# A change to a kernel

A Trainium2 kernel in raw Bass. Each change is traced through the code before it is run; then its result is given, and at the end why.

## The inputs

From the reference program:

~~~python
D_MODEL = 1024
BATCH = 1
SEQ = 256
DEPTH = 2
GRID_W = 64
CTX_LEN = 256
BRANCH_WIDTH = D_MODEL // 2
N_BRANCH = 3
HEAD_DIM = 64
NA_HEADS = BRANCH_WIDTH // HEAD_DIM
NA_KH_MAX = 8
NA_KW = 16
ROPE_THETA = 10000.0
NEG_INF = -1e30
POOL_WINDOWS = (2, 4, 8, 16)
POOL_GROUPS = len(POOL_WINDOWS)
POOL_GROUP_DIM = BRANCH_WIDTH // POOL_GROUPS
HY_ORDER = 2
HY_SHORT = 3
HY_EMB_DIM = 33
HY_FILTER_HIDDEN = 64
HY_MIN_DECAY = math.log(1e-2) / 0.3
HY_MAX_DECAY = math.log(1e-2) / 1.5
N_EXPERTS = 16
N_GROUPS = 4
EXPERTS_PER_GROUP = N_EXPERTS // N_GROUPS
TOP_K = 2
EXPERT_FF = D_MODEL // 2
N_MOD = 6
RMS_EPS = 1e-6
POOL_OFF = 3 * BRANCH_WIDTH
HY_OFF = POOL_OFF + BRANCH_WIDTH
GATE_OFF = HY_OFF + (HY_ORDER + 1) * BRANCH_WIDTH
IN_WIDTH = GATE_OFF + N_BRANCH * D_MODEL
kernel_name = 'hybrid_natten_pool_hyena_moe_dit'
~~~

The reference program's inputs, by name, type and shape:

~~~text
x: float32 [1, 256, 1024]
c: float32 [1, 1024]
ctx: float32 [1, 256, 1024]
c_ctx: float32 [1024]
norm1_g: float32 [2, 1024]
norm2_g: float32 [2, 1024]
w_mod: float32 [2, 1024, 6144]
b_mod: float32 [2, 6144]
w_in: float32 [2, 1024, 6656]
rpb: float32 [2, 8, 15, 31]
pool_w: float32 [2, 4, 128, 128]
pool_scale: float32 [2, 512]
hy_short_w: float32 [2, 3, 1536]
hy_short_b: float32 [2, 1536]
hy_w1: float32 [2, 33, 64]
hy_b1: float32 [2, 64]
hy_freq: float32 [2, 64]
hy_w2: float32 [2, 64, 64]
hy_b2: float32 [2, 64]
hy_w3: float32 [2, 64, 2048]
hy_skip: float32 [2, 2, 512]
w_branch: float32 [2, 3, 512, 1024]
w_out: float32 [2, 1024, 1024]
w_router: float32 [1024, 16]
router_bias: float32 [16]
w_gate_e: float32 [2, 16, 1024, 512]
w_up_e: float32 [2, 16, 1024, 512]
w_down_e: float32 [2, 16, 512, 1024]
final_g: float32 [1024]
~~~

## The kernel

This version passes the check below. Parts that the changes do not touch are left out, as marked.

~~~python
from contextlib import ExitStack
import concourse.bass as bass
from concourse import mybir
P = 128
D = 1024
DK = D // P
SEQ = 256
CTX = 256
NT = SEQ + CTX
DEPTH = 2
BW = D // 2
BK = BW // P
# ... lines 13 to 20 left out
MOD_T = N_MOD * DK
# ... lines 22 to 34 left out
RS = 3
RW = 2048
WS = 4
AHEAD = 2
MOD_C = 24
IN_C = 14
MERGE_C = 18
OUT_C = 4
# ... lines 43 to 47 left out
HALVES = 2 * (IN_C + 2 * MERGE_C // 3 + OUT_C)
C_G1, C_G2, C_BMOD = 0, 8, 16
C_PS = C_BMOD + MOD_T
C_TAP = C_PS + BK
# ... lines 52 to 54 left out
C_N = C_FILT + 3
IN_ORDER = [8, 9, 10, 11, 12, 13, 6, 7, 0, 1, 2, 3, 4, 5]
# ... lines 57 to 62 stand in the diff
TWO_PI = 6.283185307179586
def build(nc, a, out):
    ctx = ExitStack()
    with ctx:
        def sb(name, shape, dt=F32):
            return ctx.enter_context(nc.sbuf_tensor(name, shape, dt))
        def sem(name):
            return ctx.enter_context(nc.semaphore(name))
        def sems(name, n=DEPTH):
            return [sem(f"{name}{i}") for i in range(n)]
        def both(name):
            return [sem(name)] * DEPTH
        def tcols(l):
            return NT if l == 0 else SEQ
        def streams(l):
            return 2 if l == 0 else 1
# ... lines 79 to 83 left out
        ring_r = nc.alloc_sbuf_tensor_at("ring_parts", [P, RS, RW], F32R, offset=ring_at)
# ... lines 85 to 98 left out
        ident, perm, tri, ones = (square[:, i, :] for i in range(4))
# ... lines 100 to 117 left out
        mix = sb("mix", [P, MIX])
        mix_b = nc.alloc_sbuf_tensor_at("mix_halves", [P, 2 * MIX], BF16, offset=mix_at)
        mix_r = nc.alloc_sbuf_tensor_at("mix_parts", [P, MIX], F32R, offset=mix_at)
        def area(o, n):
            assert o + n <= MIX
            return mix[:, o:o + n]
        ys = area(0, 6144).rearrange("p (n c t) -> p n c t", n=3, c=BK)
        qT = ys[:, 0]
        ys_pool = ys[:, 1]
# ... lines 127 to 132 left out
        ys_hi = [mix_r[:, 10240:10240 + 12 * t].rearrange("p (n c t) -> p n c t", n=3, c=BK) for t in (NT, SEQ)]
        ys_lo = mix_r[:, 0:6144].rearrange("p (n c t) -> p n c t", n=3, c=BK)
        wb_hi = mix_r[:, 20480:22528]
        ctx_in, ctx_hi, ctx_lo = (v[:, :, SEQ:NT] for v in (xT, h_hi, h_lo))
        def in_context(l, at):
            return l == 1 and order[at][0] == "merge" and order[at][2] % 6 == 4
        mg_hi = [mix_r[:, 10240:10240 + 8 * t].rearrange("p (k t) -> p k t", k=DK) for t in (NT, SEQ)]
        mg_lo = mix_r[:, 0:4096].rearrange("p (k t) -> p k t", k=DK)
        merged = area(6144, 4096).rearrange("p (k t) -> p k t", k=DK)
# ... lines 142 to 148 stand in the diff
        def by_layer(name, n, rows=P):
            return [area(p[name], n)[0:rows] for p in places]
# ... lines 151 to 160 left out
        mrow = work[:, 3072:4096].rearrange("p (i c) -> p i c", i=2)
# ... lines 162 to 173 left out
        rtmp = area(16384, 512).rearrange("p (i t) -> p i t", i=2)
        rope = area(16896, 512).rearrange("p (i t) -> p i t", i=2)
# ... lines 176 to 181 left out
        gate_t = work[:, 0:1024].rearrange("p (i t) -> p i t", i=2)
# ... lines 183 to 191 left out
        share2 = area(5504, 16).rearrange("p (b x) -> p b x", x=2)
        share = area(5568, 8)
# ... lines 194 to 199 stand in the diff
        cnt_u, over_idx = counts[:, 0:1], counts[:, 1:2]
        wsel = sb("wsel", [P, 2, 4])
# ... lines 202 to 234 left out
        bank = [ctx.enter_context(nc.psum_tensor(f"bank{i}", [P, 512], F32)) for i in range(8)]
# ... lines 236 to 240 left out
        ring_used = sem("ring_used")
        w_h = sem("weight_half_leading")
        w_l = sem("weight_half_split")
        w_u = sem("weight_half_used")
# ... lines 245 to 253 left out
        m_ev = both("mod_rows_copied")
# ... lines 255 to 265 left out
        j_pe = sems("proj_products")
        j_c = both("conv_centre")
        j_d = sems("proj_taken_dve")
        j_a = both("proj_taken_act")
        pw_pe = both("pool_products")
        pw_a = both("pool_scaled")
# ... lines 272 to 292 left out
        g_yl = sem("branch_in_split")
        g_wc = sem("branch_weights_beside_ring")
        g_wh = sem("branch_weights_leading")
        g_wl = sem("branch_weights_split")
        g_pe = sems("merge_products")
        g_t = both("gate_tanh")
# ... lines 299 to 358 left out
        def mbank(i):
            return bank[5 + i % 2]
# ... lines 361 to 381 left out
        def merge_chunk(m):
            n, r = divmod(m, DK)
            return 6 * n + 3 * (r // 4) + 2 * (r % 4 // 2)
        order = [("mod", 0, k) for k in range(DK)]
        for l in range(DEPTH):
            order.append(("in", l, 0))
            for g in range(2 * IN_C - AHEAD):
                if g % 2 == 0:
# ... lines 390 to 405 stand in the diff
            n = (4, 8)[l]
            return i if s == 0 else n + (s - 1) * (n + n // 2) + i
# ... lines 408 to 411 left out
        def expert_chunk(l):
            pieces = {}
# ... lines 414 to 425 left out
        def full_at(idx):
            return 16 * (idx // RS + 1)
# ... lines 428 to 430 left out
        def _(sp):
# ... lines 432 to 449 left out
            def expert_load(l, c):
# ... lines 451 to 477 left out
                src = a[name][l, e].rearrange("(p k) n -> p (k n)", p=P)[:, h * 2048:(h + 1) * 2048]
                sp.dma_start(raw(l, c), src).then_inc(x_full[piece_sem(l, c)], 16)
            def filter_tables(l):
                if l == 0:
                    sp.dma_start(cc[:, 0, :], a["c_cols"]).then_inc(s_ldf[l], 16)
                    sp.dma_start(par[0][:], a["par0"]).then_inc(s_ldf[l], 16)
                for dst, src in ((fz[l], a["filter_in"]), (fw1[l], a["hy_w1"][l]), (fw2[l], a["hy_w2"][l])):
                    sp.dma_start(dst, src).then_inc(s_ldf[l], 16)
                if l == 0:
                    sp.dma_start(square[:], a["square"]).then_inc(s_ld, 16)
                    sp.dma_start(xT[:], a["x_cols"]).then_inc(s_ld, 16)
# ... lines 489 to 501 left out
            def mod_piece(p):
                if p:
                    sp.wait_ge(m_us, p)
                else:
# ... lines 506 to 513 stand in the diff
                for at in range(lo, before_experts[l]):
                    kind, ll, i = order[at]
                    if at == lo and l == 0:
                        filter_tables(l)
                    if at == lo + RS * (1 - l):
                        filter_transforms(l)
                    if at == at_of[("in", l, 1)]:
                        tables(l)
                    if kind == "mod":
                        k = 1
                        src = a["w_mod"][ll, i % DK * P:(i % DK + 1) * P, i // DK * RW:(i // DK + 1) * RW]
                        src = src.rearrange("p (k n) -> p k n", k=1)
                    else:
                        src, k = chunk_src(l, i + {"in": 0, "merge": IN_C, "out": IN_C + MERGE_C}[kind])
                    if kind == "merge" and in_context(l, at):
                        sp.wait_ge(ring_full[at % RS], full_at(at - RS))
                        if i < 6:
                            sp.wait_ge(n_x, 3 * DK)
                        else:
                            sp.wait_ge(ring_used, direct_to[at - 6])
                        for x in range(2):
                            sp.dma_start(ctx_in[:, 4 * x:4 * x + 4], src[:, :, x * SEQ:(x + 1) * SEQ]).then_inc(g_wc, 16)
                        sp.nop().then_inc(ring_full[at % RS], 16)
# ... lines 537 to 549 stand in the diff
                most = sp.value_load(cnt_u[0:1, 0:1], min_val=0, max_val=NT)
                sp.wait_ge(x_hd[l], 16 * l + 1)
                with sp.If(most > CAP[l]):
                    X = CAP[0] // CAP[l]
                    with sp.Fori(0, tcols(l) // CAP[l] - 1) as r:
                        with sp.Fori(0, E_N // X) as q:
# ... lines 556 to 573 left out
        def _(pool):
            for l in range(DEPTH):
                T = tcols(l)
                nt = T // P
                def trail(q, slot, x, raw):
                    pool.wait_ge(w_h, q + 1)
# ... lines 580 to 591 stand in the diff
                        pool.wait_ge(y_z[l], 2 * streams(l) * BK)
# ... lines 593 to 601 stand in the diff
                for m in range(AHEAD, DK):
                    trail(q0 + m0 + 3 * DK + m, m % WS, m % 2, at_of[("out", l, m // 2)] % RS)
# ... lines 604 to 610 left out
                def gather(e, dst, done):
                    pool.indirect_dma_start(
                        out=dst, out_offset=None, in_=h_rows[l][0:tcols(l), :],
                        in_offset=bass.IndirectOffsetOnAxis(ap=e, axis=0)).then_inc(done, 16)
# ... lines 615 to 671 left out
                with pool.Else():
                    if l == 0:
                        pool.nop().then_inc(z_r, 1)
# ... lines 675 to 677 left out
            for k in range(GAINS):
                pool.wait_ge(z_x[DEPTH - 1], 16 * (DEPTH - 1) + 2 * (k + 1))
                pool.tensor_scalar(gained[:, k, :], xT[:, k, 0:SEQ], fin_g[:, k:k + 1], None, ALU.mult).then_inc(n_x, 1)
        @block.tensor
        def _(pe):
            mm = nc.tensor.matmul
# ... lines 684 to 688 left out
            def norm_sum_added(inst, cols):
                pe.wait_ge(n_ad, inst // 2 + 1)
                mm(norm_bank(inst)[:, 0:cols], ones, nrm[:, 1, 0:cols], start=True, stop=True).then_inc(n_mm, 1)
            def mm3(dst, stat, mov, start, stop):
                first = mm(dst, stat[0], mov[0], start=start, stop=False)
                mm(dst, stat[1], mov[0], start=False, stop=False)
                return first, mm(dst, stat[0], mov[1], start=False, stop=stop)
# ... lines 696 to 702 stand in the diff
                if i == 2 and k == 0:
                    pe.wait_ge(m_tk[l], 3 * l + 1)
                if l:
                    pe.wait_ge(s_lds, transforms_to(0) + 16 * (DK * i + k + 1))
                    w = mod_next
                else:
                    at = at_of[("mod", l, DK * i + k)]
                    pe.wait_ge(ring_full[at % RS], full_at(at))
                    w = ring[:, at % RS]
                for c in range(4):
                    last = mm(mbank(i)[32 * c:32 * c + 32, :], csil[:, k, :], w[:, c * 512:(c + 1) * 512],
                              start=k == 0, stop=k == DK - 1)
                last.then_inc(m_us if l else ring_used, 1)
            def filter_in(l, i):
                if i == 0:
                    pe.wait_ge(s_ldf[l], 16 * (8 if l else 5))
                    mm(bank[2][0:HY_H, 0:SEQ], fw1[l], fz[l], start=True, stop=True).then_inc(f_p[l], 1)
                else:
                    pe.wait_ge(f_a[l], 6 * l + 1)
                    mm(bank[3][0:HY_H, 0:SEQ], fw2[l], fhid[l][1], start=True, stop=True).then_inc(f_p[l], 1)
# ... lines 723 to 777 left out
            for l in range(DEPTH):
                T = tcols(l)
                S = streams(l)
                q0 = l * HALVES
                def w_part(slot, k):
                    return w_hi[:, slot, k, :], w_lo[:, slot, k, :]
                def h_part(k, c0, c1):
                    return h_hi[:, k, c0:c1], h_lo[:, k, c0:c1]
                if l:
                    for k in range(DK):
# ... lines 788 to 805 stand in the diff
                        first, last = mm3(bank[6 + j % 2][:, 0:256].rearrange("p (x n) -> p x n", x=2),
# ... lines 807 to 823 stand in the diff
                        pe.wait_ge(f_d[l], 10 * l + 10)
                    elif g >= 2:
# ... lines 826 to 828 left out
                    proj_tile(g)
                    if g == 1:
                        spectra_a(l, 1)
                    elif g == 2:
                        spectra_b(l, 1)
                    if l == 0 and g in MOD_AFTER:
                        i, k = divmod(2 * MOD_AFTER[g], DK)
                        for h in range(2):
                            mod(l, 1 + i, k + h)
# ... lines 838 to 844 stand in the diff
                       ).then_inc(pw_pe[l], 1)
                pe.wait_ge(pw_a[l], 4 * l + BK)
                n = 0
                for o in range(HY_O):
                    for s in range(S):
# ... lines 850 to 852 left out
                        for j in range(2):
# ... lines 854 to 866 stand in the diff
                                for f in range(2):
                                    last = mm(bank[4 + c // 2][:, c % 2 * SEQ + i * P:c % 2 * SEQ + (i + 1) * P],
# ... lines 869 to 878 stand in the diff
                        if u >= 2:
# ... lines 880 to 888 stand in the diff
                def scores(v):
# ... lines 890 to 894 left out
                    if s == 0:
                        for h, rows in enumerate(halves):
                            mm(b[h][:, 0:SEQ], qrot[rows, c, x * P:(x + 1) * P], krot[rows, c, :], start=True, stop=True)
                    for h, rows in enumerate(halves):
                        mm(b[h][:, SEQ:NT] if s == 0 else b[h][:, 0:SEQ], qT[rows, c, s * SEQ + x * P:s * SEQ + (x + 1) * P],
                           kT[rows, c, SEQ:NT], start=True, stop=True).then_inc(a_sc[l], 1)
# ... lines 901 to 923 left out
                for v in range(U + 1):
                    if v + 2 < U:
                        scores(v + 2)
                    if v < U:
# ... lines 928 to 975 stand in the diff
                    if m >= 2:
# ... lines 977 to 979 left out
                    for k in range(DK):
                        if m == 0:
                            pe.wait_ge(h_l, 2 * DK * l + DK + k + 1)
                        first, last = mm3(bank[m % 2][:, 0:T], w_part(m % WS, k), (mg_hi[l][:, k, 0:T], mg_lo[:, k, 0:T]),
                                          k == 0, k == DK - 1)
                        if k == 0 and m:
                            first.then_inc(w_u, 1)
# ... lines 987 to 993 stand in the diff
                norm_sum_added(2 * l + 1, T)
                nt = T // P
                pe.wait_ge(q_io[l], 32 * (l + 1))
                for k in range(DK):
# ... lines 998 to 1000 left out
                    last = mm(bank[7][0:E_N, 0:T], wrt[:, k, :], hTs[2 * l + 1][:, k, 0:T], start=k == 0, stop=k == DK - 1)
# ... lines 1002 to 1275 left out
        def _(act):
# ... lines 1277 to 1312 left out
            def lead_h(inst, k):
                act.wait_ge(n_h, inst * DK + k + 1)
                act.wait_ge(n_c[0], inst * DK + k + 1)
                A(h_hi[:, k, :], hTs[inst][:, k, :], ACT.Copy).then_inc(h_h, 1)
# ... lines 1317 to 1319 left out
            def mod_rows(l, i):
                if l:
# ... lines 1322 to 1328 stand in the diff
                    act.wait_ge(m_co[l], 3 * l + 1)
                A(mrow[:, i % 2, :], mbank(i)[:, :], ACT.Copy).then_inc(m_ev[l], 1)
# ... lines 1331 to 1333 left out
            def spectrum_a(l, o):
                act.wait_ge(f_p[l], 8 * l + 4 + 3 * o)
                A(spec[:, o, 0, :], bank[2][:, :], ACT.Copy)
                A(spec[:, o, 1, :], bank[3][:, :], ACT.Copy).then_inc(f_a[l], 1)
            def spectrum_b(l, o):
                act.wait_ge(f_p[l], 8 * l + 5 + 3 * o)
                A(spec[:, o, 2, :], bank[2][:, :], ACT.Copy).then_inc(act_c, 1)
                A(spec[:, o, 3, :], bank[3][:, :], ACT.Copy)
                act.wait_ge(act_c, 2 * l + o + 1)
                A(spec[0:1, o, 2, :], bank[4][0:1, :], ACT.Copy).then_inc(f_a[l], 1)
            act.wait_ge(s_ldf[0], 16 * 5)
            A(cc[:, 1, :], cc[:, 0, :], ACT.Exp, scale=-1.0).then_inc(s_c, 1)
# ... lines 1346 to 1355 left out
            for l in range(DEPTH):
                T = tcols(l)
                S = streams(l)
                pc = par[l]
                q0 = l * HALVES
                def lead(q, slot, x, raw, full):
                    act.wait_ge(ring_full[raw], full)
                    if not isinstance(q, int) or q >= WS:
                        act.wait_ge(w_u, q - (WS - 1))
                    A(w_hi[:, slot], rview(raw, 8)[:, :, x * P:(x + 1) * P], ACT.Copy).then_inc(w_h, 1)
                def lead_in(q):
                    at = half_at(l, q)
                    lead(q0 + q, q % WS, q % 2, at % RS, full_at(at))
# ... lines 1369 to 1376 left out
                for g in range(12):
                    lead_in(g + AHEAD)
                    act.wait_ge(j_pe[l], g + 1)
# ... lines 1380 to 1382 left out
                    A(dst, bank[g % 2][:, 0:T], ACT.Identity, scale=pc[:, C_TAP + 12 + g:C_TAP + 13 + g],
                      bias=pc[:, C_SB + g:C_SB + g + 1]).then_inc(j_c[l], 1)
                    if g == 1:
                        spectrum_a(l, 1)
                    elif g == 2:
                        spectrum_b(l, 1)
                    if l == 0 and g in (7, 11):
                        mod_rows(l, g // 7 if g == 7 else 2)
                for g in range(12, 16):
                    lead_in(g + AHEAD)
                for c in range(BK):
                    act.wait_ge(pw_pe[l], 4 * l + c + 1)
                    A(ys_pool[:, c, 0:T], bank[c][:, 0:T], ACT.Copy, scale=pc[:, C_PS + c:C_PS + c + 1]
                      ).then_inc(pw_a[l], 1)
                done = [16]
                def take_tiles(n):
# ... lines 1399 to 1413 stand in the diff
                    done[0] += n
                for n in range(2 * S):
                    if n:
                        act.wait_ge(y_f[l], 16 * l + 4 * n)
# ... lines 1418 to 1424 stand in the diff
                    w = NT if units[v][2] == 0 else SEQ
                    for h in range(2):
# ... lines 1427 to 1440 left out
                def attended(v):
# ... lines 1442 to 1444 left out
                    A(qT[:, c, col:col + P], bank[6 + v % 2][:, 0:P], ACT.Copy).then_inc(a_o[l], 1)
# ... lines 1446 to 1460 left out
                def branch_in(n, h):
                    at = at_of[("merge", l, 6 * n + 3 * h + 1)]
                    if l and h:
                        act.wait_ge(g_wc, 32 * (n + 1))
                    else:
                        act.wait_ge(ring_full[at % RS], full_at(at))
                    if l == 0 and n + h:
                        act.wait_ge(g_pe[l], 2 * DK * n + 8 * h - 1)
                    elif l and n:
                        act.wait_ge(g_pe[l], 2 * DK * (n - 1) + 8 * h + 7)
                    if l and h:
                        A(ctx_hi, ctx_in, ACT.Copy).then_inc(g_wh, 1)
                    else:
                        A(wb_hi, ring[:, at % RS], ACT.Copy).then_inc(g_wh, 1)
# ... lines 1475 to 1478 left out
                for n in range(3):
                    for m in range(DK):
                        if l == 0 and m % 4 == 0:
                            branch_in(n, m // 4)
                        q = n * DK + m + AHEAD
                        if q < 3 * DK:
# ... lines 1485 to 1494 stand in the diff
                            branch_in(n + 1, 0)
                        if m and n == 2:
# ... lines 1497 to 1507 stand in the diff
                    if m >= 4:
                        norm_square(2 * l + 1, T, S, m - 4)
                    if l + 1 < DEPTH and m in (4, 6):
                        filter_sin(l + 1, m // 6)
                def split(c):
# ... lines 1513 to 1515 left out
                    A(xhi[c % XH], raw(0, c), ACT.Copy).then_inc(x_wh, 1)
# ... lines 1517 to 1527 left out
                A(logit[:, 0:T], bank[7][0:E_N, 0:T], ACT.Copy).then_inc(q_ex[l], 1)
# ... lines 1529 to 1608 left out
        def _(dve):
            V = nc.vector
            chain = [0]
            def link(ins, n=1):
                chain[0] += n
                ins.then_inc(dve_c, 1)
                dve.wait_ge(dve_c, chain[0])
# ... lines 1616 to 1738 left out
            for l in range(DEPTH):
                T = tcols(l)
# ... lines 1741 to 1840 left out
                for i, (src, dst) in enumerate(((qT, qrot), (kT, krot))):
# ... lines 1842 to 1848 stand in the diff
                units = units_of[l]
# ... lines 1850 to 1904 left out
                for n in range(3):
                    for m in range(DK):
                        if l == 0 and m % 4 == 0:
                            branch_in(n, m // 4)
                        dve.wait_ge(g_t[l], 3 * DK * l + n * DK + m + 1)
                        dve.wait_ge(g_pe[l], n * (2 * DK) + 2 * m + 2)
# ... lines 1911 to 1920 left out
                        elif l and m == 6 and n < 2:
                            branch_in(n + 1, 0)
                        if m and n == 2:
# ... lines 1924 to 1930 stand in the diff
                    inst = 2 * l + 1
# ... lines 1932 to 1940 left out
                for m in range(DK):
                    dve.wait_ge(o_pe[l], DK * l + m + 1)
                    for s in range(S):
# ... lines 1944 to 1950 stand in the diff
                    if m >= 3:
# ... lines 1952 to 2259 left out
    perm = np.zeros((P, P))
# ... lines 2261 to 2299 left out
def kernel(x, c, ctx, c_ctx, norm1_g, norm2_g, w_mod, b_mod, w_in, rpb, pool_w, pool_scale,
# ... lines 2301 to 2323 left out
    data["rpb_win"] = pad[:, :, 5 - r + slot, 63 + k - q].reshape(DEPTH, HEADS, P, 6, GRID)
    data["fin_g"] = cols(final_g)
    data["w_router"] = np.asarray(w_router).reshape(DK, P, E_N).transpose(1, 0, 2)
    data["router_bias"] = np.broadcast_to(np.asarray(router_bias), (P, E_N))
    for name, v in (("w_mod", w_mod), ("w_in", w_in), ("pool_w", pool_w), ("hy_w1", hy_w1), ("hy_w2", hy_w2),
# ... lines 2329 to 2335 stand in the diff
        arrays[f"in_{name}"] = v
        aps[name] = nc.dram_tensor(f"in_{name}", v.shape, mybir.dt.from_np(v.dtype), kind="ExternalInput").ap()
# ... lines 2338 to 2341 left out
~~~

## The check

Each version is built for the chip and then run in the instruction-level simulator with its race detector on. The run must end, and the outputs must be finite and agree with the reference within bounds. A version can fail by a data race, a semaphore race, a deadlock, NaN or inf, wrong values, a read of memory that it has not written, or a refusal by the build. The simulator fills memory that was never written with NaN and refuses most reads of bytes that still belong to an earlier tile. The race detector takes semaphore waits and drains, with what follows from them, as order. Queue order serves between TensorE's matmuls and transposes, except in the row-tile case below; on another engine it does not order a compute instruction's write after an earlier compute instruction's read, whatever the distance. It also counts as data races, when nothing orders them, two engines on one PSUM bank and 32-partition quadrant, reads included; two matmuls from different row tiles of one tiling mode into one bank and quadrant; and two Pool instructions in which different Q7 cores both read or both write the same 16 partitions, the cores being counted from each operand's start partition. A wait on an engine's compute instruction covers its earlier compute instructions. Most reads of SBUF or PSUM bytes last written under another tensor's name are refused, padding included.

## Change 1, to the kernel above

~~~diff
--- before.py
+++ after.py
@@ -57,6 +57,10 @@
 GATE_C0 = 14
 MOD_AFTER = {g: p for p, g in enumerate((1, 3, 4, 6, 7, 8, 10, 11))}
 MOD_COLS = {8: 1, 12: 2}
+PRE = [6, 3]
+TAKEN = 16 + PRE[0]
+SHORT, LONG = 0.36, 0.68
+ROOM = dict(start=(9.5, 11.0), rows=1.4, spectra=10.5, inverse=7.5)
 GAINS = 4
 POOL_PAD = 8
 POOL_L = SEQ + 2 * POOL_PAD
@@ -142,7 +146,7 @@
         hTs = [area(10240, 2048 if inst == 3 else 4096).rearrange("p (k t) -> p k t", k=DK) for inst in range(5)]
         cc = area(5376, 6 * DK).rearrange("p (i k) -> p i k", i=3)
         mod_next = area(16384, 2048)
-        mrow_next = area(19968, 512)
+        mrows_next = [area(o, 512) for o in (19968, 19968, 14336)]
         places = [dict(w3s=0, decay=2048, fz=3072, fw1=3328, fw2=3392, fhid=4096, fang=4864, fpm=6144, fraw=8192),
                   dict(w3s=4096, decay=6144, fz=14336, fw1=14592, fw2=14656, fang=14720, fhid=15232, fpm=12288,
                        fraw=18432, late_fpm=8192, late_fraw=0, late_fhid=22016)]
@@ -194,6 +198,8 @@
         pair = area(5584, 8).rearrange("p (i j x) -> p i j x", i=2, j=2)
         y_hi, y_lo = mix_r[:, 15360:16384], mix_r[:, 16384:17408]
         token_of, token_of_zeros = mix_r[:, 5888:6144], mix_r[:, 5888:6400]
+        ahead = sb("gates_ahead", [P, max(PRE[0] * NT, PRE[1] * SEQ)])
+        gates_ahead = [ahead[:, 0:PRE[l] * t].rearrange("p (m t) -> p m t", m=PRE[l]) for l, t in enumerate((NT, SEQ))]
         tidx = sb("tidx", [P, 64], U32)
         didx = sb("didx", [P, 2, 4], U32)
         counts = sb("counts", [P, 2], U32)
@@ -390,16 +396,35 @@
                     order.append(("in", l, (g + AHEAD) // 2))
                 if l == 0 and g in MOD_AFTER:
                     order += [("mod", l, DK + 2 * MOD_AFTER[g] + h) for h in range(2)]
-            order += [("merge", l, i) for i in range(MERGE_C)] + [("out", l, i) for i in range(OUT_C)]
+            first = sorted({merge_chunk(m) for m in range(PRE[l])})
+            order += [("merge", l, i) for i in first + [i for i in range(MERGE_C) if i not in first]]
+            order += [("out", l, i) for i in range(OUT_C)]
             assert len(order) == before_experts[l]
         assert len(order) == MOD_C + DEPTH * (IN_C + MERGE_C + OUT_C)
         at_of = {c: p for p, c in enumerate(order)}
         split_c = [kind in ("in", "out") or kind == "merge" and i % 3 != 1 for kind, _, i in order]
         def half_at(l, q):
-            return at_of[("in", l, q // 2)] if q < 2 * IN_C else at_of[("merge", l, 0)]
-        def fill(l, where):
-            k = 2 // streams(l)
-            return (k, 2 * k, k)[where]
+            return at_of[("in", l, q // 2)] if q < 2 * IN_C else at_of[("merge", l, merge_chunk(q - 2 * IN_C))]
+        def step_us(l, u):
+            return LONG if 4 <= u < 8 or l == 0 and not 8 <= u < 16 else SHORT
+        def fill_plan(l):
+            sizes = [step_us(l, u) for u in range(16 + PRE[l]) for _ in range(DK)]
+            rooms = [ROOM["start"][l]]
+            for n in range(2 * streams(l)):
+                rooms += [ROOM["rows"], ROOM["spectra"], ROOM["inverse"]]
+            plan, at = [], 0
+            for room in rooms:
+                n = 0
+                while at < len(sizes) and room > 0:
+                    room -= sizes[at]
+                    at, n = at + 1, n + 1
+                plan.append(n)
+            left = len(sizes) - at
+            return plan, [left * (u + 1) // 8 - left * u // 8 for u in range(8)]
+        def taken_by(l):
+            plan, swaps = fill_plan(l)
+            ends = [sum(plan[:3 * n + 1]) // DK for n in range(2 * streams(l) + 1)]
+            return [b - a for a, b in zip([0] + ends[1:], ends[1:])] + [16 + PRE[l] - ends[-1]]
         halves_to = [2 * sum(split_c[:i + 1]) for i in range(len(order))]
         direct_to = [i + 1 - sum(split_c[:i + 1]) for i in range(len(order))]
         def gate_up_chunk(l, s, i):
@@ -506,8 +531,10 @@
                     sp.wait_ge(a_o[0], len(units_of[0]))
                 i, k = divmod(p, DK)
                 sp.dma_start(mod_next, a["w_mod"][1, k * P:(k + 1) * P, i * RW:(i + 1) * RW]).then_inc(s_lds, 16)
-            mod_behind = {at_of[("merge", 0, 0)] + 6 * n + i: [8 * n + k for k in ks] for n in range(3)
-                          for i, ks in ((2, (0,)), (3, (1, 2, 3)), (5, (4,)), (6, (5, 6, 7)))}
+            base = at_of[("merge", 0, 0)]
+            mod_behind = {base + 5: [0], base + 6: [1, 2, 3], base + 8: [4], base + 9: [5, 6, 7], base + 11: [8],
+                          base + 12: [9, 10, 11], base + 14: [12], base + 15: [13, 14, 15], base + 17: [16],
+                          base + 18: [17, 18, 19], base + 19: [20], base + 20: [21], base + 21: [22, 23]}
             once_behind = (6, 9, 12)
             for l in range(DEPTH):
                 lo = before_experts[l - 1] if l else 0
@@ -537,13 +564,13 @@
                         continue
                     slot_free(at)
                     sp.dma_start(rview(at % RS, k), src).then_inc(ring_full[at % RS], 16)
+                    if l == 0 and at == base + 20:
+                        sp.wait_ge(g_pe[l], 6 * DK)
+                        filter_tables(l + 1)
                     for p in mod_behind.get(at, []):
                         mod_piece(p)
                     if l and kind == "merge" and i in once_behind:
                         expert_load(l, once_behind.index(i))
-                if l + 1 < DEPTH:
-                    sp.wait_ge(g_pe[l], 6 * DK)
-                    filter_tables(l + 1)
                 for c in range(len(once) if l else 0, EXP_C):
                     expert_load(l, c)
                 sp.wait_ge(q_ix[l], l + 1)
@@ -580,12 +607,18 @@
                     pool.tensor_tensor(w_lo[:, slot], rview(raw, 8)[:, :, x * P:(x + 1) * P],
                                        w_hi[:, slot].bitcast(F32), ALU.subtract).then_inc(w_l, 1)
                 q0 = l * HALVES
-                for q in range(2 * IN_C + AHEAD):
+                def trail_ahead(q):
                     trail(q0 + q, q % WS, q % 2, half_at(l, q) % RS)
+                early = 2 * IN_C + AHEAD + max(0, sum(taken_by(l)[:-1]) - 16 - 1)
+                for q in range(early):
+                    trail_ahead(q)
                 pool.wait_ge(y_m[l], 8 * l + 4 * streams(l))
                 pool.dma_start(rope, a["rope"]).then_inc(r_ld[l], 16)
                 pool.dma_start(colmask, a["colmask"]).then_inc(r_ld[l], 16)
                 for c in range(BK):
+                    if c == 2:
+                        for q in range(early, 2 * IN_C + AHEAD + PRE[l]):
+                            trail_ahead(q)
                     if c >= 2:
                         pool.wait_ge(a_mx[l], 2 * ((c - 2) * 2 * streams(l) + 2))
                     else:
@@ -593,9 +626,12 @@
                     pool.dma_start(bias[:, c % 2], a["rpb_win"][l, 2 * c:2 * c + 2].rearrange("h p s j -> p h s j")
                                    ).then_inc(b_ld[l][c % 2], 16)
                 m0 = 2 * IN_C
-                with pool.Fori(0, 3) as n:
+                for m in range(PRE[l] + AHEAD, DK + AHEAD):
+                    trail_ahead(m0 + m)
+                with pool.Fori(0, 2) as n:
                     for m in range(AHEAD, DK + AHEAD):
-                        trail(n * DK + (q0 + m0 + m), m % WS, m % 2, (at_of[("merge", l, 0)] + merge_chunk(m)) % RS)
+                        trail(n * DK + (q0 + m0 + DK + m), m % WS, m % 2,
+                              (at_of[("merge", l, 6)] + merge_chunk(m)) % RS)
                 pool.wait_ge(h_l, 2 * DK * l + DK + 4)
                 pool.dma_start(wrt, a["w_router"]).then_inc(q_io[l], 16)
                 pool.dma_start(iota, a["iota"]).then_inc(q_io[l], 16)
@@ -696,7 +732,7 @@
             def mod_columns(l, i):
                 pe.wait_ge(m_ev[l], 3 * l + i + 1)
                 for x in range(4):
-                    rows = mrow_next if l else mrow[:, i % 2]
+                    rows = mrows_next[i] if l else mrow[:, i % 2]
                     last = tp(mbank(i)[:, x * P:(x + 1) * P], rows[:, x * P:(x + 1) * P], ident)
                 last.then_inc(m_co[l], 1)
             def mod(l, i, k):
@@ -788,18 +824,24 @@
                         norm_sum(2 * l, NT, k)
                     pe.wait_ge(z_x[l - 1], 16 * l)
                     filters(l, 1)
-                def proj_tile(g):
-                    cols = NT if g >= 20 else T
+                def proj_steps(g):
+                    cols = NT if 20 <= g < 24 else T
+                    q = g if g < 24 else g - 4
                     b = bank[g % 2 if g < 12 else g % 4 if g < 16 else 6 + g % 2]
-                    pe.wait_ge(w_l, q0 + g + 1)
+                    pe.wait_ge(w_l, q0 + q + 1)
                     for k in range(DK):
                         if g == 0:
                             pe.wait_ge(h_l, 2 * DK * l + k + 1)
-                        first, last = mm3(b[:, 0:cols], w_part(g % WS, k), h_part(k, 0, cols), k == 0, k == DK - 1)
+                        first, last = mm3(b[:, 0:cols], w_part(q % WS, k), h_part(k, 0, cols), k == 0, k == DK - 1)
                         if g and k == 0:
-                            first.then_inc(w_u, 1)
-                    last.then_inc(j_pe[l], 1)
-                def value_tile(i, j):
+                            first.then_inc(w_u, 2 if g == 32 else 1)
+                        if k == DK - 1:
+                            last.then_inc(j_pe[l], 1)
+                        yield
+                def proj_tile(g):
+                    for _ in proj_steps(g):
+                        pass
+                def value_steps(i, j):
                     pe.wait_ge(w_l, q0 + 24 + 2 * i + 2)
                     for k in range(DK):
                         w = [v[:, 2 * i:2 * i + 2, k, :] for v in (w_hi, w_lo)]
@@ -807,17 +849,19 @@
                                           h_part(k, j * P, (j + 1) * P), w, k == 0, k == DK - 1)
                         if j + k == 0:
                             first.then_inc(w_u, 2 if i else 1)
-                    last.then_inc(j_pe[l], 1)
-                done = [0]
-                def fill_tiles(n):
-                    for u in range(done[0], done[0] + n):
+                        if k == DK - 1:
+                            last.then_inc(j_pe[l], 1)
+                        yield
+                def all_fill_steps():
+                    for u in range(16 + PRE[l]):
                         if u >= 2:
-                            pe.wait_ge(j_a[l], 16 * l + u - 1)
-                        if u < 8:
-                            proj_tile(16 + u)
-                        else:
-                            value_tile((u - 8) // 4, u % 4)
-                    done[0] += n
+                            pe.wait_ge(j_a[l], TAKEN * l + u - 1)
+                        yield from value_steps((u - 8) // 4, u % 4) if 8 <= u < 16 else proj_steps(16 + u)
+                steps = all_fill_steps()
+                plan, swap_plan = fill_plan(l)
+                def fill_steps(n):
+                    for _ in range(n):
+                        next(steps)
                 for g in range(16):
                     if g in (14, 15):
                         pe.wait_ge(f_a[l], 6 * l + 6)
@@ -838,7 +882,7 @@
                     if l == 0 and g in MOD_COLS:
                         mod_columns(l, MOD_COLS[g])
                 pe.wait_ge(m_tk[l], 3 * l + 3)
-                fill_tiles(fill(l, 0))
+                fill_steps(plan[0])
                 for c in range(BK):
                     pe.wait_ge(j_d[l], 12 + c + 1)
                     mm(bank[c][:, 0:T], poolw[:, c, :], ypool[:, c, 0:T], start=True, stop=True
@@ -854,13 +898,12 @@
                             for c in range(BK):
                                 last = tp(bank[4 + j][:, c * P:(c + 1) * P], hy_f[:, j, c, :], ident)
                             last.then_inc(y_tp[l], 1)
-                        if n:
-                            fill_tiles(fill(l, 0))
+                        fill_steps(plan[3 * n + 1])
                         pe.wait_ge(y_zt[l], 8 * l + 2 * n + 2)
                         for f in (0, 2, 1, 3):
                             mm(bank[f][:], dft_z[:, f * P:(f + 1) * P], zt[:, f // 2, :], start=True, stop=True
                                ).then_inc(y_f[l], 1)
-                        fill_tiles(fill(l, 1))
+                        fill_steps(plan[3 * n + 2])
                         pe.wait_ge(y_m[l], 8 * l + 2 * n + 2)
                         for c in range(BK):
                             for i in range(2):
@@ -869,10 +912,8 @@
                                               hy_y[:, 2 * i + f, c * P:(c + 1) * P], dft_i[:, 2 * i + f, :],
                                               start=f == 0, stop=f == 1)
                             last.then_inc(y_i[l], 1)
-                        fill_tiles(fill(l, 2))
+                        fill_steps(plan[3 * n + 3])
                         n += 1
-                pe.wait_ge(j_pe[l], 32)
-                pe.nop().then_inc(w_u, 2)
                 for i, src in enumerate((qT, kT)):
                     for c in range(BK):
                         u = i * BK + c
@@ -880,9 +921,12 @@
                             pe.wait_ge(r_d[l], 8 * l + u - 1)
                         elif u == 0:
                             pe.wait_ge(y_z[l], 2 * S * BK)
-                            pe.wait_ge(j_a[l], 16 * l + 16)
-                        mm(bank[6 + u % 2][:, 0:SEQ], perm, src[:, c, 0:SEQ], start=True, stop=True
+                            pe.wait_ge(j_a[l], TAKEN * l + 8)
+                        mm(bank[2 + u % 2][:, 0:SEQ], perm, src[:, c, 0:SEQ], start=True, stop=True
                            ).then_inc(r_pe[l], 1)
+                        fill_steps(swap_plan[u])
+                pe.wait_ge(j_pe[l], 32 + PRE[l])
+                pe.nop().then_inc(w_u, 1)
                 pe.wait_ge(r_d[l], 8 * l + 8)
                 units = units_of[l]
                 U = len(units)
@@ -928,48 +972,64 @@
                         transposes(v)
                     if v:
                         values(v - 1)
+                def gate(n, m, done, carry=None):
+                    pe.wait_ge(w_l, n * DK + (q0 + 2 * IN_C + m + 1))
+                    for k in range(DK):
+                        first, last = mm3(bank[m % 2][:, 0:T], w_part(m % WS, k), h_part(k, 0, T), k == 0, k == DK - 1)
+                        if k == 0 and carry is not None:
+                            first.then_inc(carry, 1)
+                    last.then_inc(done, 1)
+                def branch(n, m, done, carry=None):
+                    h, r = divmod(m, 4)
+                    bslot = at_of[("merge", l, 6 * n + 3 * h + 1)] % RS
+                    if m == 0:
+                        pe.wait_ge(g_yl, n + (3 * l + 1))
+                    if r == 0:
+                        pe.wait_ge(g_wl, n * 2 + (6 * l + h + 1))
+                    for k in range(BK):
+                        if l and h:
+                            w = [v[:, r // 2 * 4 + k, r % 2 * P:(r % 2 + 1) * P] for v in (ctx_hi, ctx_lo)]
+                        else:
+                            w = [v.rearrange("p (k n) -> p k n", k=BK)[:, k, r * P:(r + 1) * P]
+                                 for v in (wb_hi, ring_r[:, bslot])]
+                        y = [v[:, n, k, 0:T] for v in (ys_hi[l], ys_lo)]
+                        first, last = mm3(bank[2 + m % 2][:, 0:T], w, y, k == 0, k == BK - 1)
+                        if k == 0 and carry is not None:
+                            first.then_inc(carry, 1)
+                    last.then_inc(g_pe[l], done)
+                pieces = [0]
+                def next_mod(n):
+                    for p in range(pieces[0], pieces[0] + n):
+                        mod(1, p // DK, p % DK)
+                    pieces[0] += n
                 pe.wait_ge(a_o[l], U)
                 for n in range(3):
                     for m in range(DK):
-                        h, r = divmod(m, 4)
-                        b_at = at_of[("merge", l, 3 * h + 1)]
-                        bslot = b_at % RS
-                        pe.wait_ge(w_l, n * DK + (q0 + 2 * IN_C + m + 1))
                         pe.wait_ge(g_d[l], n * DK + (m + 1))
-                        def gate(carry):
-                            for k in range(DK):
-                                first, last = mm3(bank[m % 2][:, 0:T], w_part(m % WS, k), h_part(k, 0, T),
-                                                  k == 0, k == DK - 1)
-                                if k == 0 and carry is not None:
-                                    first.then_inc(carry, 1)
-                            last.then_inc(g_pe[l], 1)
-                        def branch(carry):
-                            for k in range(BK):
-                                if l and h:
-                                    w = [v[:, r // 2 * 4 + k, r % 2 * P:(r % 2 + 1) * P] for v in (ctx_hi, ctx_lo)]
-                                else:
-                                    w = [v.rearrange("p (k n) -> p k n", k=BK)[:, k, r * P:(r + 1) * P]
-                                         for v in (wb_hi, ring_r[:, bslot])]
-                                y = [v[:, n, k, 0:T] for v in (ys_hi[l], ys_lo)]
-                                first, last = mm3(bank[2 + m % 2][:, 0:T], w, y, k == 0, k == BK - 1)
-                                if k == 0 and carry is not None:
-                                    first.then_inc(carry, 1)
-                            last.then_inc(g_pe[l], 1)
-                        if r < 3:
-                            gate(w_u if m == 4 else None)
-                            if m == 0:
-                                pe.wait_ge(g_yl, n + (3 * l + 1))
-                            if r == 0:
-                                pe.wait_ge(g_wl, n * 2 + (6 * l + h + 1))
-                            branch(w_u)
+                        if n == 0 and m < PRE[l]:
+                            if m == 4:
+                                gate(0, PRE[l], j_pe[l], ring_used)
+                                next_mod(1)
+                            branch(0, m, 2, w_u if m == 4 else None)
+                        elif n == 0 and l == 0:
+                            branch(0, m, 2)
+                            if m == DK - 1:
+                                next_mod(1)
+                                gate(0, m, j_pe[l], ring_used)
+                        elif m % 4 < 3:
+                            gate(n, m, g_pe[l], w_u if m == 4 else None)
+                            branch(n, m, 1, w_u)
                         else:
-                            branch(None)
-                            gate(ring_used)
-                        if l == 0:
-                            mod(1, n, m)
-                            if n and m == 2:
-                                mod_columns(1, n - 1)
-                    pe.wait_ge(g_pe[l], n * (2 * DK) + (2 * DK))
+                            branch(n, m, 1)
+                            gate(n, m, g_pe[l], ring_used)
+                        if l == 0 and (n or m in (3, 5)):
+                            next_mod(1)
+                        if l == 0 and n and m == 5:
+                            mod_columns(1, n - 1)
+                    if n == 0 and l == 0:
+                        pe.wait_ge(j_pe[l], 32 + DK)
+                    else:
+                        pe.wait_ge(g_pe[l], n * (2 * DK) + (2 * DK))
                     pe.nop().then_inc(w_u, 1)
                 for m in range(DK):
                     pe.wait_ge(w_l, q0 + 2 * IN_C + 3 * DK + m + 1)
@@ -987,7 +1047,9 @@
                     last.then_inc(o_pe[l], 1)
                     if l + 1 < DEPTH and m in (1, 4):
                         filter_in(l + 1, m // 4)
-                    if l == 0 and m == 2:
+                    if l == 0 and m < 4:
+                        next_mod(1)
+                    if l == 0 and m == 5:
                         mod_columns(1, 2)
                 pe.wait_ge(o_pe[l], DK * l + DK)
                 pe.nop().then_inc(w_u, 1)
@@ -1322,7 +1384,7 @@
                     act.wait_ge(m_us, DK * (i + 1))
                     if i:
                         act.wait_ge(m_co[l], 3 * l + i)
-                    A(mrow_next, mbank(i)[:, :], ACT.Copy).then_inc(m_ev[l], 1)
+                    A(mrows_next[i], mbank(i)[:, :], ACT.Copy).then_inc(m_ev[l], 1)
                     return
                 act.wait_ge(ring_used, direct_to[at_of[("mod", l, DK * i + DK - 1)]])
                 if i == 2:
@@ -1399,15 +1461,19 @@
                     for g in range(done[0], done[0] + n):
                         if g < 24:
                             lead_in(g + AHEAD)
-                        elif g % 4 == 0:
+                        elif g in (24, 28):
                             for x in range(2):
                                 lead_in(26 + (g - 24) // 2 + x)
+                        if g >= 32:
+                            lead_in(g - 4 + AHEAD)
                         act.wait_ge(j_pe[l], g + 1)
                         b = bank[6 + g % 2]
                         if g < 20:
                             A(qT[:, g - 16, 0:T], b[:, 0:T], ACT.Copy, scale=DH ** -0.5).then_inc(j_a[l], 1)
                         elif g < 24:
                             A(kT[:, g - 20, :], b[:, :], ACT.Copy).then_inc(j_a[l], 1)
+                        elif g >= 32:
+                            A(gates_ahead[l][:, g - 32, :], b[:, 0:T], ACT.Copy).then_inc(j_a[l], 1)
                         else:
                             h, j = divmod(g - 24, 4)
                             A(vtok[:, j, h * 256:(h + 1) * 256], b[:, 0:256], ACT.Copy).then_inc(j_a[l], 1)
@@ -1418,7 +1484,8 @@
                     for j in range(2):
                         act.wait_ge(y_tp[l], 8 * l + 2 * n + j + 1)
                         A(zt[:, j, :], bank[4 + j][:, :], ACT.Copy).then_inc(y_zt[l], 1)
-                    take_tiles(sum(fill(l, w) for w in range(3)))
+                    take_tiles(taken_by(l)[n])
+                take_tiles(taken_by(l)[-1])
                 units = units_of[l]
                 U = len(units)
                 def exps(v):
@@ -1485,10 +1552,16 @@
                             at = at_of[("merge", l, merge_chunk(q))]
                         else:
                             at = at_of[("out", l, (q - 3 * DK) // 2)]
-                        lead(q0 + 2 * IN_C + q, q % WS, q % 2, at % RS, full_at(at))
-                        act.wait_ge(g_pe[l], 2 * DK * n + 2 * m + (2 if m % 4 == 3 else 1))
+                        if n or m >= PRE[l]:
+                            lead(q0 + 2 * IN_C + q, q % WS, q % 2, at % RS, full_at(at))
+                        if n == 0 and l == 0:
+                            if m >= PRE[l]:
+                                act.wait_ge(j_pe[l], 32 + m + 1)
+                        elif n or m >= PRE[l]:
+                            act.wait_ge(g_pe[l], 2 * DK * n + 2 * m + (2 if m % 4 == 3 else 1))
                         act.wait_ge(g_d[l], n * DK + m + 1)
-                        A(gate_t[:, m % 2, 0:T], bank[m % 2][:, 0:T], ACT.Tanh, scale=0.5).then_inc(g_t[l], 1)
+                        gate_v = gates_ahead[l][:, m, :] if n == 0 and m < PRE[l] else bank[m % 2][:, 0:T]
+                        A(gate_t[:, m % 2, 0:T], gate_v, ACT.Tanh, scale=0.5).then_inc(g_t[l], 1)
                         if l and m == 2:
                             branch_in(n, 1)
                         elif l and m == 6 and n < 2:
@@ -1497,11 +1570,11 @@
                             lead_merged(m - 1)
                         if m == 1 and n < 2:
                             parts_in(n + 1)
-                        if l == 0 and n and m == 0:
+                        if l == 0 and n and m == 4:
                             mod_rows(1, n - 1)
                 lead_merged(DK - 1)
                 for m in range(AHEAD, DK):
-                    if l == 0 and m == AHEAD:
+                    if l == 0 and m == 6:
                         mod_rows(1, 2)
                     at = at_of[("out", l, m // 2)]
                     lead(q0 + 2 * IN_C + 3 * DK + m, m % WS, m % 2, at % RS, full_at(at))
@@ -1842,7 +1915,7 @@
                     for c in range(BK):
                         u = i * BK + c
                         dve.wait_ge(r_pe[l], 8 * l + u + 1)
-                        link(V.tensor_tensor(rtmp[:, 0, :], bank[6 + u % 2][:, 0:SEQ], rope[:, 1, :], ALU.mult))
+                        link(V.tensor_tensor(rtmp[:, 0, :], bank[2 + u % 2][:, 0:SEQ], rope[:, 1, :], ALU.mult))
                         link(V.tensor_tensor(rtmp[:, 1, :], src[:, c, 0:SEQ], rope[:, 0, :], ALU.mult))
                         V.tensor_tensor(dst[:, c, :], rtmp[:, 0, :], rtmp[:, 1, :], ALU.add).then_inc(r_d[l], 1)
                         dve.wait_ge(r_d[l], 8 * l + u + 1)
@@ -1924,7 +1997,7 @@
                             trail_merged(m - 1)
                         if m == 1 and n < 2:
                             parts_in(n + 1)
-                        if l == 0 and n and m == 3:
+                        if l == 0 and n and m == 6:
                             mod_take(1, n - 1)
                 trail_merged(DK - 1)
                 def squares_added(k):
@@ -1944,7 +2017,7 @@
                         v = xT[:, m, s * SEQ:(s + 1) * SEQ]
                         V.scalar_tensor_tensor(v, bank[m % 2][:, s * SEQ:(s + 1) * SEQ], half_gate[:, m, s:s + 1], v,
                                                ALU.mult, ALU.add).then_inc(o_d[l], 1)
-                    if l == 0 and m == 3:
+                    if l == 0 and m == 6:
                         mod_take(1, 2)
                     if l + 1 < DEPTH and m in (1, 4):
                         angle(l + 1, m // 4)
@@ -2329,7 +2402,7 @@
                     ("hy_w3", hy_w3), ("w_branch", w_branch), ("w_out", w_out), ("w_gate_e", w_gate_e),
                     ("w_up_e", w_up_e), ("w_down_e", w_down_e)):
         data[name] = v
-    nc = bacc.Bacc("TRN2", target_bir_lowering=False, num_devices=1)
+    nc = bacc.Bacc("TRN2", target_bir_lowering=False, num_devices=1, dynamic_dma_scratch_size=4096)
     arrays, aps = {}, {}
     for name, v in data.items():
         v = np.ascontiguousarray(v)
~~~

### Trace

1. Hunks in order.
 - Constants `PRE`, `TAKEN = 22`, `SHORT`, `LONG`, `ROOM`.
 - `mrows_next` replaces `mrow_next`; the third sits at mix 14336..14848.
 - New SBUF tensor `gates_ahead`, F32.
 - The merge order and `half_at` change; `step_us`, `fill_plan` and `taken_by` appear.
 - SP: `mod_behind` is retimed and `filter_tables(l + 1)` moves to `base + 20`.
 - Pool: trails are split into `early` and the rest, and the Fori runs 2 trips.
 - PE: tile fills become a generator of k-steps. The swaps move from banks 6/7 to 2/3. Gates ahead count on `j_pe`, and `mod` calls move.
 - ACT: `take_tiles` also takes gates; leads, tanh and `mod_rows` move.
 - DVE: swap banks and `mod_take` move. The builder gets `dynamic_dma_scratch_size=4096`.

2. Space. `gates_ahead` has max(6·512, 3·256) = 3072 columns, so 12288 bytes per partition. The Trainium skill's SBUF page puts the DMA scratch at 16 KiB per partition; setting 4096 frees 12288 bytes if that was the default. The sums match, and no other tensor grows.

3. Merge order. `merge_chunk(m)` for m = 0..7 gives 0,0,2,2,3,3,5,5. Layer 0 orders chunks 0,2,3,1,4,5,6…; layer 1 orders 0,2,1,3,4,5,6…. Are the direct chunks 1 and 4 still released in ring order? In layer 0 chunk 1 is released by `gate(0, PRE[l], j_pe[l], ring_used)` at m=4, after branch m=3. Chunk 4 is released by the gate at m=7, after its last branch. That is the order of `direct_to`.

4. `w_u`, layer 0. Tiles g=1..23 give 23, the value tiles add 1 then 2 (26), and g=32 adds 2 (28). Then g=33..37 give 33 and the nop 34, which covers halves 0..33. Branch m=4 gives 35 and the closing nop 36, which is 28+8. Layer 1 reaches 31 after its three gates ahead, 32 and 33 at m=4, 35 at m=6 and 36 at the nop. ACT's `act.wait_ge(w_u, q - (WS - 1))` keeps its meaning.

5. `j_pe` and `g_pe`. Layer 0 `j_pe` is 38 after the fills, 39 after gate 6 and 40 after gate 7. ACT waits for `32 + m + 1` = 39 and 40, and PE for `32 + DK` = 40. `g_pe` rises by 2 per branch to 16. In layer 1, three branches give 6, then m=3 gives 7 and 8; ACT waits for 8 there and 9 at m=4. All agree.

6. Plan for layer 0. LONG steps fill 9.5 in 14. Cumulative steps are 14; 17, 33, 45; 48, 64, 85; 89, 119, 135; 138, 154, 166; 10 are left for the swaps. `taken_by` is [5, 5, 6, 4, 2]. Can PE ask for a tile ACT has not reached? The first fill has 14 steps, so only u=0 and u=1, and neither waits. Step 16 (u=2) lies after the row transposes; ACT copies both `zt` parts without needing more of PE and then takes tile 0. Later, u=11 starts at step 88 before the `y_zt` wait and needs 10 taken, and 10 have been. u=17 at step 136 needs 16 and has 16. Layer 0 closes.

7. Pool in layer 0. `early` = 30+20−17 = 33, so halves 0..32. PE reaches step 166, inside u=20, which uses half 32. Half 33 is trailed at c=2 after `y_z`, and u=21 starts only in the swaps. This closes.

8. Plan for layer 1. `step_us(1, u)` is SHORT for u=0..3. The start room is 11.0: 30 steps use 10.8, leaving 0.2, so a 31st is taken and `plan[0]` = 31. With eight steps a tile, these cover u=0, 1, 2 and most of 3. Does u=2 wait? `all_fill_steps` runs `pe.wait_ge(j_a[l], TAKEN * l + u - 1)` for u≥2, so the 17th `next(steps)` issues a wait for `j_a` ≥ 22+2−1 = 23.

9. Who raises `j_a` to 23? `j_a = both("proj_taken_act")` is one semaphore, and layer 0 leaves it at 16+6 = 22. Every printed increment is in ACT's `take_tiles`. In layer 1 its first call stands in `for n in range(2 * S)`, after the printed block `for c in range(BK): act.wait_ge(pw_pe[l], 4 * l + c + 1)`. For l=1, c=0 that needs `pw_pe` ≥ 5.

10. Who raises `pw_pe` to 5? Layer 0 leaves 4. The only increment is PE's pool product, `mm(bank[c][:, 0:T], poolw[:, c, :], ...).then_inc(pw_pe[l], 1)`, which comes after `fill_steps(plan[0])`. PE cannot pass step 16 until ACT takes tile 0, and ACT cannot take tile 0 until PE issues the pool product. The removed `fill_tiles(fill(l, 0))` gave two tiles in layer 1, which stopped just before the wait. ACT's lines from the `lead_in` loop through the pool copies to `done = [16]` are printed together, and no `take_tiles` call lies between them. The cycle is closed on every schedule.

11. The remaining stages of layer 1 would have been [7, 7, 5] taken tiles with `early` = 30. They are consistent, but execution does not reach them.

12. Swap banks. Banks 2/3 were last the forward spectra. `pe.wait_ge(y_z[l], 2 * S * BK)` follows DVE's use of the products, so reuse is ordered. DVE reads `bank[2 + u % 2]` after `r_pe`, and PE rewrites only after the wait on `r_d`. The fills stay in banks 6/7.

13. `mrows_next[2]` covers 14336..14848, and layer 1 `fw2` starts at 14656. Is ACT's write at out m=6 after PE's `filter_in(1, 1)` at m=4? `mod_rows` waits `m_us` ≥ 24, which PE raises at out m=3, and `m_co`, which is earlier still. The printed lines give no wait on the m=4 product. The bodies of `norm_square` and `filter_sin` are left out, so an ordering through them cannot be excluded. A data race in layer 0 is possible here.

14. Weighing. The certain fault is the layer 1 wait cycle: PE on `j_a` ≥ 23, ACT on `pw_pe` ≥ 5. It needs no unseen line. The overlap of `mrows_next[2]` with `fw2` would come earlier in the run, but rests partly on lines left out. The forecast is a hang at the start of layer 1's fills, with a data race as the alternative.

Verdict before the run: it deadlocks (chance of passing: 4 in 100).

### Result

The version failed with a data race.

~~~text
RaceCondition: Single-core race (core 0)
READ(mix) without proper synchronization with prior op WRITE(mix) which is Activation instruction #272, but this READ is only synchronized with Activation instructions through #269.
Prior Instruction I-10517 : ACT Activation wait:S[mod_columns_ready]>=5 out=[dt.float32@mix_set+14336:[[22528, 128], [1, 512]]] in=[dt.float32@bank5_set:[[512, 128], [1, 512]], 0, 1, 0] func=ActivationFunctionType.Copy  update:S[mod_rows_copied]++1
Current Instruction I-4247 :  PE Matmult wait:S[filter_act]>=7 out=[dt.float32@bank3_set:[[512, 64], [1, 256]]] in=[dt.float32@mix_set+15488:[[22528, 64], [1, 256]], dt.float32@mix_set+14656:[[22528, 64], [1, 64]]] start_tensor_calc=True stop_tensor_calc=True tile_size=(64, 64) tile_position=(0, 0)  update:S[filter_pe]++1
  F
~~~

## Trying a fix

Step 13: Activation #272 writes `mrows_next[2]` at mix+14336, 512 wide; I-4247, `filter_in(1, 1)`, reads `fw2` at mix+14656. Rows need bytes outside the tables: `ahead` is idle after its tanh reads. Steps 8 to 10 stand behind it, so the layer 1 start room shrinks too.

~~~diff
--- before.py
+++ after.py
@@ -61,5 +61,5 @@
 TAKEN = 16 + PRE[0]
 SHORT, LONG = 0.36, 0.68
-ROOM = dict(start=(9.5, 11.0), rows=1.4, spectra=10.5, inverse=7.5)
+ROOM = dict(start=(9.5, 5.7), rows=1.4, spectra=10.5, inverse=7.5)
 GAINS = 4
 POOL_PAD = 8
@@ -147,5 +147,5 @@
         cc = area(5376, 6 * DK).rearrange("p (i k) -> p i k", i=3)
         mod_next = area(16384, 2048)
-        mrows_next = [area(o, 512) for o in (19968, 19968, 14336)]
+        mrows_next = [area(19968, 512), area(19968, 512)]
         places = [dict(w3s=0, decay=2048, fz=3072, fw1=3328, fw2=3392, fhid=4096, fang=4864, fpm=6144, fraw=8192),
                   dict(w3s=4096, decay=6144, fz=14336, fw1=14592, fw2=14656, fang=14720, fhid=15232, fpm=12288,
@@ -200,4 +200,5 @@
         token_of, token_of_zeros = mix_r[:, 5888:6144], mix_r[:, 5888:6400]
         ahead = sb("gates_ahead", [P, max(PRE[0] * NT, PRE[1] * SEQ)])
+        mrows_next.append(ahead[:, 0:512])
         gates_ahead = [ahead[:, 0:PRE[l] * t].rearrange("p (m t) -> p m t", m=PRE[l]) for l, t in enumerate((NT, SEQ))]
         tidx = sb("tidx", [P, 64], U32)
~~~

The third rows no longer touch `fz`, `fw1` or `fw2`; `g_t` with `g_d`, and later `j_pe`, order the reuse of `ahead` without new space. Layer 1 starts with 16 steps, before the `j_a` wait; stages end at 54 and 101, `taken_by` is [6, 6, 7], 51 steps go to the swaps, and `early` stays 30. Left-out code around bank 5 and layer 1's later stages remains the risk. Chance of passing: 72 in 100.

The patched version passed the check.

The run confirms that the third row in `ahead[:, 0:512]` is clear of the layer 1 tables, and that layer 1 runs through with 16 steps at the start. The two hunks that move the row cure the reported race; by the count, the `ROOM` hunk removes the layer 1 cycle. No hunk adds a wait. The shorter room gives up 15 early steps of layer 1's first fill. The failing run never reached the layer 1 cycle, so the `ROOM` hunk was not tested alone. The patched version was not run on a chip.

## Why change 1 failed

A read must be ordered against the prior write of its bytes, and the message supplies that rule. A semaphore wait orders PE only after the ACT instructions up to the one that raised it, and the row copy comes later in ACT's stream. Before change 1 the single row at 19968 lay clear of `fw2`, so these lines needed no such wait.

A chip can be harmed: the Trainium skill's overview calls unsynchronised access to the same memory by parallel engines a real hazard, and the row can overwrite live filter weights before PE reads them. Making that read wait for the row copy would not help, since it would then read the row; the write has to come after the read or go elsewhere.

The trace in hindsight. Step 13 met the very pair and stopped: "an ordering through them cannot be excluded". Step 14 then ranked the layer 1 cycle above it, although the race lies in layer 0 and is met earlier.

The printed order settles more than step 13 used. The `filter_sin` call for ACT's iteration 6, which should consume the m=4 product, stands at the end of that iteration, after `mod_rows`. Iteration 5 holds a lead and `norm_square` for k=1. That lead needs `w_u` of q0+54, which PE likely reaches at out m=2, so it gives no order after out m=4. Only the bodies of `norm_square` and `filter_sin`, the latter called in iteration 4 too, stay unseen, and the run shows that they gave none.

Steps 8 to 10 recount correctly: `plan[0]` is 31, PE wants `j_a` ≥ 23 and ACT wants `pw_pe` ≥ 5. That hang was not run, since the race stopped the version first. In the patched version `plan[0]` is 16, so PE issues the pool products before the generator reaches its first `j_a` wait.

To carry over. When a change gives a buffer a new place and a later write, list the live tenants of those columns and find what orders the write after their last read. Rank an earlier race above a hang in a later layer.
